# A change to a kernel

A Trainium2 kernel in Tile for eight cores. Each change is traced through the code before it is run; then its result is given, and at the end why.

## The inputs

From the reference program:

~~~python
D_MODEL = 2048
BATCH = 1
SEQ = 256
DEPTH = 1
ATTN_HEADS = 8
HEAD_DIM = 128
ATTN_WIDTH = ATTN_HEADS * HEAD_DIM
CONV_WIDTH = D_MODEL // 2
CONV_K = 3
MOBA_BLOCK = 256
MOBA_TOP_K = 3
QUERY_CHUNK = 64
D_FF = 4 * D_MODEL
PLE_DIM = 256
RMS_EPS = 1e-6
IN_SIZES = (ATTN_WIDTH, ATTN_WIDTH, ATTN_WIDTH, CONV_WIDTH, CONV_WIDTH, CONV_WIDTH, D_MODEL, D_MODEL)
IN_COLS = sum(IN_SIZES)
kernel_name = 'hybrid_moba_shortconv_block'
_drawn_inputs = setup_float32
def setup_float32(seed: int = 0) -> dict:
    key = jax.random.key(0)
    ks = jax.random.split(key, 16)
    f32 = jnp.float32
    def nrm(k, shape, scale):
        return jax.random.normal(k, shape, f32) * scale
    def gain(k, shape):
        return 1.0 + 0.05 * jax.random.normal(k, shape, f32)
    return {
        'x': nrm(ks[0], (BATCH, SEQ, D_MODEL), 1.0),
        'p': nrm(ks[1], (DEPTH, BATCH, SEQ, PLE_DIM), 1.0),
        'g_mix': gain(ks[2], (DEPTH, D_MODEL)),
        'w_in': nrm(ks[3], (DEPTH, D_MODEL, IN_COLS), D_MODEL ** -0.5),
        'g_q': gain(ks[4], (DEPTH, HEAD_DIM)),
        'g_k': gain(ks[5], (DEPTH, HEAD_DIM)),
        'w_conv': nrm(ks[6], (DEPTH, CONV_K, CONV_WIDTH), CONV_K ** -0.5),
        'w_attn_out': nrm(ks[7], (DEPTH, ATTN_WIDTH, D_MODEL), ATTN_WIDTH ** -0.5),
        'w_conv_out': nrm(ks[8], (DEPTH, CONV_WIDTH, D_MODEL), CONV_WIDTH ** -0.5),
        'w_o': nrm(ks[9], (DEPTH, D_MODEL, D_MODEL), D_MODEL ** -0.5),
        'g_mlp': gain(ks[10], (DEPTH, D_MODEL)),
        'w_up': nrm(ks[11], (DEPTH, D_MODEL, D_FF), D_MODEL ** -0.5),
        'w_down': nrm(ks[12], (DEPTH, D_FF, D_MODEL), D_FF ** -0.5),
        'g_ple': gain(ks[13], (DEPTH, D_MODEL)),
        'w_ple_gate': nrm(ks[14], (DEPTH, D_MODEL, D_MODEL), D_MODEL ** -0.5),
        'w_ple_proj': nrm(ks[15], (DEPTH, PLE_DIM, D_MODEL), PLE_DIM ** -0.5),
    }
def setup_float32(seed=0):
    import zlib
    import numpy as np
    out = dict(_drawn_inputs(seed))
    spreads = {}
    factors = {'g_q': 8.0, 'g_k': 8.0, 'g_ple': 23.076}
    for name, (base, spread) in spreads.items():
        noise = np.random.default_rng([zlib.crc32(name.encode()), seed]).standard_normal(out[name].shape)
        drawn = base * np.exp(spread * noise) if base else spread * noise
        out[name] = __import__('jax').numpy.asarray(drawn.astype(out[name].dtype))
    for name, factor in factors.items():
        out[name] = (out[name] * factor).astype(out[name].dtype)
    return out
def setup_inputs():
    return {k: jnp.asarray(v).astype(jnp.bfloat16) for k, v in setup_float32(0).items()}
~~~

## The kernel

This version passes the check below.

~~~python
import concourse.bass as bass
from concourse import mybir
BF = mybir.dt.bfloat16
F32 = mybir.dt.float32
ALU = mybir.AluOpType
ACTF = mybir.ActivationFunctionType
AX = mybir.AxisListType
G = [list(range(8))]
A8 = ("core_a", "core_b", "hbm")
EPS = 1e-6
NEG = -1e30
def input_shard_spec():
    return {
        "w_attn_out": (None, None, A8),
        "w_conv_out": (None, None, A8),
        "w_o": (None, None, A8),
        "w_up": (None, None, A8),
        "w_down": (None, A8, None),
        "w_ple_gate": (None, None, A8),
        "w_ple_proj": (None, None, A8),
        "w_conv": (None, None, A8),
        "g_mlp": (None, A8),
        "g_ple": (None, A8),
    }
def kernel(tc, ins, outs):
    nc = tc.nc
    out = outs[0]
    pid = nc.sync.partition_id()
    pid_a = nc.scalar.partition_id()
    V, S, P, T = nc.vector, nc.scalar, nc.gpsimd, nc.tensor
    SYNC = mybir.DependencyInfo(mybir.DependencyClass.Sync, mybir.DependencyReason.DATA)
    with tc.sbuf_pool(name="w", bufs=1) as wp, tc.sbuf_pool(name="ar", bufs=1) as ar, tc.sbuf_pool(name="sb", bufs=1) as sb, tc.psum_pool(name="ps", bufs=6) as ps, tc.psum_pool(name="pt", bufs=2) as pt:
        uid = [0]
        def tl(shape, dt=F32, pool=sb, tag=None):
            uid[0] += 1
            kw = {"tag": tag} if tag else {}
            return pool.tile(shape, dt, name=f"t{uid[0]}", **kw)
        def at_(off, shape, dt=F32):
            uid[0] += 1
            return ar.tile(shape, dt, name=f"a{uid[0]}", offset=off)
        def mmp(shape, dt=F32):
            uid[0] += 1
            return ps.tile(shape, dt, name=f"m{uid[0]}", tag="mm")
        def smp(shape, dt=F32):
            uid[0] += 1
            return pt.tile(shape, dt, name=f"s{uid[0]}", tag="sm")
        idf = tl([128, 128])
        P.memset(idf[:], 0.0)
        P.affine_select(out=idf[:], in_=idf[:], compare_op=ALU.not_equal, fill=1.0, base=0, pattern=[[-1, 128]], channel_multiplier=1)
        idb = tl([128, 128], BF)
        P.tensor_copy(out=idb[:], in_=idf[:])
        mask = tl([128, 384])
        P.memset(mask[:], 0.0)
        for o in (0, 256):
            P.affine_select(out=mask[:, o:o + 128], in_=mask[:, o:o + 128], compare_op=ALU.is_ge, fill=NEG, base=0, pattern=[[-1, 128]], channel_multiplier=1)
        inv128 = tl([128, 128], BF)
        P.memset(inv128[:], 1.0 / 128)
        epsc = tl([128, 1])
        P.memset(epsc[:], EPS)
        mhalf = tl([128, 2])
        P.memset(mhalf[:], -0.5)
        onec = tl([128, 2], BF)
        P.memset(onec[:], 1.0)
        loads = []
        def load(dst, src, gated=True, eng=None):
            d = (eng or nc.sync).dma_start(out=dst, in_=src)
            if gated:
                if len(loads) >= 2:
                    tc.add_manual_dep(d.ins, loads[-2].ins.name, SYNC, reason="pace")
                loads.append(d)
            return d
        xt = at_(40 * 1024, [128, 2, 2048], BF)
        xv = ins["x"][0].rearrange("(t p) c -> p t c", p=128)
        for q in range(4):
            load(xt[:, :, 512 * q:512 * q + 512], xv[:, :, 512 * q:512 * q + 512], gated=False)
        gr = tl([32, 128], BF)
        P.memset(gr[:], 0.0)
        load(gr[0:16, :], ins["g_mix"][0].rearrange("(k p) -> k p", p=128), False, S)
        load(gr[16:18, :], ins["g_mlp"][0].rearrange("(k p) -> k p", p=128), False, S)
        load(gr[18:20, :], ins["g_ple"][0].rearrange("(k p) -> k p", p=128), False, S)
        load(gr[20:21, :], ins["g_q"][:, :], False, S)
        load(gr[21:22, :], ins["g_k"][:, :], False, S)
        load(gr[22:25, :], ins["w_conv"][0], False, S)
        wz = {}
        def load_z(nm, base, off, w):
            wz[nm] = at_(off * 1024, [128, 16, w], BF)
            load(wz[nm][:], ins["w_in"][0, :, bass.ds(pid * w + base, w)].rearrange("(k p) c -> p k c", p=128))
        for i, nm in enumerate(("q", "k", "v")):
            load_z(nm, 1024 * i, 4 * i, 128)
        xo = tl([128, 2, 256], BF)
        load(xo[:], ins["x"][0, :, bass.ds(pid_a * 256, 256)].rearrange("(t p) c -> p t c", p=128), False, S)
        pn = tl([128, 2, 256], BF)
        load(pn[:], ins["p"][0, 0].rearrange("(t p) c -> p t c", p=128), False, S)
        wpp = tl([128, 2, 256], BF, wp)
        load(wpp[:], ins["w_ple_proj"][0].rearrange("(k p) c -> p k c", p=128), False, S)
        for nm, i in (("cc", 4), ("cx", 5), ("cb", 3)):
            load_z(nm, 1024 * i, 4 * i, 128)
        load_z("ga", 6144, 24, 256)
        load_z("gc", 8192, 32, 256)
        wao = tl([128, 8, 256], BF, wp)
        load(wao[:], ins["w_attn_out"][0].rearrange("(k p) c -> p k c", p=128))
        wco = tl([128, 8, 256], BF, wp)
        load(wco[:], ins["w_conv_out"][0].rearrange("(k p) c -> p k c", p=128))
        wo = tl([128, 16, 256], BF, wp)
        load(wo[:], ins["w_o"][0].rearrange("(k p) c -> p k c", p=128))
        wup = []
        for i in range(8):
            w = tl([128, 2, 1024], BF, wp)
            load(w[:], ins["w_up"][0, 256 * i:256 * i + 256, :].rearrange("(k p) c -> p k c", p=128))
            wup.append(w)
        wdn = []
        for i in range(8):
            w = tl([128, 2048], BF, wp) if i < 6 else at_((32 + 4 * (i - 6)) * 1024, [128, 2048], BF)
            load(w[:], ins["w_down"][0, 128 * i:128 * i + 128, :])
            wdn.append(w)
        wg = at_(24 * 1024, [128, 16, 256], BF)
        load(wg[:], ins["w_ple_gate"][0].rearrange("(k p) c -> p k c", p=128))
        gps = smp([128, 32], BF)
        T.transpose(gps[:], gr[:], idb[0:32, 0:32])
        gT = tl([128, 32])
        V.tensor_copy(out=gT[:], in_=gps[:])
        gqs = tl([128, 1])
        V.tensor_scalar(out=gqs[:], in0=gT[:, 20:21], scalar1=128.0 ** -0.5, scalar2=None, op0=ALU.mult)
        hT = at_(48 * 1024, [128, 16, 256], BF)
        ssx = tl([128, 2, 4])
        junk = tl([128, 512], BF)
        for q in range(4):
            tp = mmp([128, 4, 256], BF)
            for k in range(4):
                for t in range(2):
                    T.transpose(tp[:, k, 128 * t:128 * t + 128], xt[:, t, 512 * q + 128 * k:512 * q + 128 * k + 128], idb[:])
            V.tensor_tensor(out=hT[:, 4 * q:4 * q + 4, :], in0=tp[:], in1=gT[:, 4 * q:4 * q + 4].unsqueeze(2).to_broadcast([128, 4, 256]), op=ALU.mult)
            for t in range(2):
                S.activation(out=junk[:], in_=xt[:, t, 512 * q:512 * q + 512], func=ACTF.Square, accum_out=ssx[:, t, q:q + 1])
        ms = tl([128, 2])
        V.tensor_reduce(out=ms[:], in_=ssx[:], axis=AX.X, op=ALU.add)
        V.tensor_scalar(out=ms[:], in0=ms[:], scalar1=1.0 / 2048, scalar2=EPS, op0=ALU.mult, op1=ALU.add)
        rstd = tl([128, 2])
        P.tensor_tensor(out=rstd[:], in0=ms[:], in1=mhalf[:], op=ALU.pow)
        def bcast_rows(dst, col):
            rep = tl([128, 128], tag="rep")
            V.tensor_copy(out=rep[:], in_=col.to_broadcast([128, 128]))
            bp = smp([128, 128])
            T.matmul(bp[:], rep[:], idf[:], start=True, stop=True)
            V.tensor_copy(out=dst, in_=bp[:])
        rbc = tl([128, 256])
        for t in range(2):
            bcast_rows(rbc[:, 128 * t:128 * t + 128], rstd[:, t:t + 1])
        rbc2 = tl([128, 256])
        V.tensor_tensor(out=rbc2[:], in0=rbc[:], in1=rbc[:], op=ALU.mult)
        def zmm(nm, c0=0, t0=0, tn=256, dst=None):
            p_ = dst if dst is not None else mmp([128, tn])[:]
            for k in range(16):
                T.matmul(p_, wz[nm][:, k, c0:c0 + 128], hT[:, k, t0:t0 + tn], start=(k == 0), stop=(k == 15))
            return p_
        qk = at_(40 * 1024, [128, 2, 256])
        V.tensor_tensor(out=qk[:, 0, :], in0=zmm("q"), in1=rbc[:], op=ALU.mult)
        V.tensor_tensor(out=qk[:, 1, :], in0=zmm("k"), in1=rbc[:], op=ALU.mult)
        sqk = at_(42 * 1024, [128, 2, 256], BF)
        S.activation(out=sqk[:], in_=qk[:], func=ACTF.Square)
        vp = mmp([128, 2, 128])
        for t in range(2):
            for k in range(16):
                T.matmul(vp[:, t, :], hT[:, k, 128 * t:128 * t + 128], wz["v"][:, k, :], start=(k == 0), stop=(k == 15))
        vn = tl([128, 2, 128], BF)
        for t in range(2):
            S.activation(out=vn[:, t, :], in_=vp[:, t, :], func=ACTF.Copy, scale=rstd[:, t:t + 1])
        msp = mmp([128, 512])
        T.matmul(msp[:], inv128[:], sqk[:].rearrange("p a b -> p (a b)"), start=True, stop=True)
        rqk = at_(43 * 1024, [128, 2, 256])
        S.activation(out=rqk[:].rearrange("p a b -> p (a b)"), in_=msp[:], func=ACTF.Ln, bias=epsc[:])
        S.activation(out=rqk[:], in_=rqk[:], func=ACTF.Exp, scale=-0.5)
        qkn = at_(45 * 1024, [128, 2, 256])
        V.scalar_tensor_tensor(out=qkn[:, 0, :], in0=qk[:, 0, :], scalar=gqs[:], in1=rqk[:, 0, :], op0=ALU.mult, op1=ALU.mult)
        V.scalar_tensor_tensor(out=qkn[:, 1, :], in0=qk[:, 1, :], scalar=gT[:, 21:22], in1=rqk[:, 1, :], op0=ALU.mult, op1=ALU.mult)
        cc_p = zmm("cc")
        scp = mmp([128, 384])
        T.matmul(scp[:, 0:128], qkn[:, 0, 0:128], qkn[:, 1, 0:128], start=True, stop=True)
        T.matmul(scp[:, 128:384], qkn[:, 0, 128:256], qkn[:, 1, :], start=True, stop=True)
        sm = at_(0, [128, 384])
        V.tensor_tensor(out=sm[:], in0=scp[:], in1=mask[:], op=ALU.add)
        nm_ = tl([128, 2])
        V.tensor_reduce(out=nm_[:, 0:1], in_=sm[:, 0:128], axis=AX.X, op=ALU.max, negate=True)
        V.tensor_reduce(out=nm_[:, 1:2], in_=sm[:, 128:384], axis=AX.X, op=ALU.max, negate=True)
        pr = at_(1536, [128, 384])
        lsum = tl([128, 2])
        S.activation(out=pr[:, 0:128], in_=sm[:, 0:128], func=ACTF.Exp, bias=nm_[:, 0:1], accum_out=lsum[:, 0:1])
        S.activation(out=pr[:, 128:384], in_=sm[:, 128:384], func=ACTF.Exp, bias=nm_[:, 1:2], accum_out=lsum[:, 1:2])
        cx_p = zmm("cx")
        rl = tl([128, 2])
        V.reciprocal(out=rl[:], in_=lsum[:])
        pb = at_(3072, [128, 384], BF)
        V.tensor_scalar(out=pb[:, 0:128], in0=pr[:, 0:128], scalar1=rl[:, 0:1], scalar2=None, op0=ALU.mult)
        V.tensor_scalar(out=pb[:, 128:384], in0=pr[:, 128:384], scalar1=rl[:, 1:2], scalar2=None, op0=ALU.mult)
        ptp = mmp([128, 3, 128], BF)
        for i in range(3):
            T.transpose(ptp[:, i, :], pb[:, 128 * i:128 * i + 128], idb[:])
        pT = at_(3072 + 768, [128, 3, 128], BF)
        V.tensor_copy(out=pT[:], in_=ptp[:])
        ov = mmp([128, 256])
        T.matmul(ov[:, 0:128], vn[:, 0, :], pT[:, 0, :], start=True, stop=True)
        T.matmul(ov[:, 128:256], vn[:, 0, :], pT[:, 1, :], start=True, stop=False)
        T.matmul(ov[:, 128:256], vn[:, 1, :], pT[:, 2, :], start=False, stop=True)
        at = tl([128, 256], BF)
        S.activation(out=at[:], in_=ov[:], func=ACTF.Copy)
        r1a = tl([128, 8, 256], BF)
        r1c = tl([128, 8, 256], BF)
        r2 = [tl([128, 8, 256], BF) for _ in range(2)]
        r3 = [tl([128, 8, 256], BF) for _ in range(2)]
        r3s = [tl([128, 8, 1]) for _ in range(2)]
        r4 = [[tl([128, 8, 128], BF) for _ in range(2)] for _ in range(2)]
        r5 = [[tl([128, 8, 128], BF) for _ in range(2)] for _ in range(2)]
        r5s = [tl([128, 8, 1]) for _ in range(2)]
        r6 = [tl([128, 8, 256], BF) for _ in range(2)]
        shared = [r1a, r1c, *r2, *r3, *r3s, *r4[0], *r4[1], *r5[0], *r5[1], *r5s, *r6]
        with tc.collective(replica_groups=G, shared_outs=[b[:] for b in shared], sems=len(shared)) as cx:
            slot = {id(b): s for b, s in zip(shared, cx.sems)}
            def gather(dst, src):
                inc = cx.remote_dma_broadcast_einops(dst[:], src, remote_sem=slot[id(dst)], repeat="R p f -> S p R f")
                cx.wait_inc(slot[id(dst)], inc, acquire=[dst[:]])
            def a2a(dst, src):
                inc = cx.remote_dma_broadcast_einops(dst[:], src, remote_sem=slot[id(dst)], rearrange="R p S f -> S p R f")
                cx.wait_inc(slot[id(dst)], inc, acquire=[dst[:]])
            gather(r1a, at[:])
            cb_p = zmm("cb")
            ca = at_(5 * 1024, [128, 256])
            V.tensor_tensor(out=ca[:], in0=cc_p, in1=rbc2[:], op=ALU.mult)
            u = at_(6 * 1024, [128, 258])
            P.memset(u[:, 0:2], 0.0)
            V.tensor_tensor(out=u[:, 2:258], in0=cx_p, in1=ca[:], op=ALU.mult)
            cy = at_(8 * 1024, [128, 256])
            V.tensor_scalar(out=cy[:], in0=u[:, 0:256], scalar1=gT[:, 22:23], scalar2=None, op0=ALU.mult)
            V.scalar_tensor_tensor(out=cy[:], in0=u[:, 1:257], scalar=gT[:, 23:24], in1=cy[:], op0=ALU.mult, op1=ALU.add)
            V.scalar_tensor_tensor(out=cy[:], in0=u[:, 2:258], scalar=gT[:, 24:25], in1=cy[:], op0=ALU.mult, op1=ALU.add)
            cbs = at_(9 * 1024, [128, 256])
            V.tensor_tensor(out=cbs[:], in0=cb_p, in1=rbc[:], op=ALU.mult)
            cv = tl([128, 256], BF)
            V.tensor_tensor(out=cv[:], in0=cbs[:], in1=cy[:], op=ALU.mult)
            gather(r1c, cv[:])
            xop = smp([128, 2, 256], BF)
            for j in range(2):
                for t in range(2):
                    T.transpose(xop[:, j, 128 * t:128 * t + 128], xo[:, t, 128 * j:128 * j + 128], idb[:])
            xoT = tl([128, 2, 256])
            V.tensor_copy(out=xoT[:], in_=xop[:])
            pTp = smp([128, 2, 256], BF)
            for j in range(2):
                for t in range(2):
                    T.transpose(pTp[:, j, 128 * t:128 * t + 128], pn[:, t, 128 * j:128 * j + 128], idb[:])
            pTs = tl([128, 2, 256], BF)
            V.tensor_copy(out=pTs[:], in_=pTp[:])
            pph = tl([128, 2, 256])
            for t in range(2):
                pp = smp([128, 256])
                for k in range(2):
                    T.matmul(pp[:], pTs[:, k, 128 * t:128 * t + 128], wpp[:, k, :], start=(k == 0), stop=(k == 1))
                S.activation(out=pph[:, t, :], in_=pp[:], func=ACTF.Copy, scale=0.5)
            ta = at_(12 * 1024, [128, 2, 256])
            tg = {"ga": ta, "gc": at_(14 * 1024, [128, 2, 256])}
            def gates(h):
                hs = slice(128 * h, 128 * h + 128)
                for nm in ("ga", "gc"):
                    gp = mmp([128, 2, 128])
                    for j in range(2):
                        zmm(nm, 128 * j, 128 * h, 128, gp[:, j, :])
                    gz = tl([128, 2, 128], tag="gz")
                    V.tensor_tensor(out=gz[:], in0=gp[:], in1=rbc[:, hs].unsqueeze(1).to_broadcast([128, 2, 128]), op=ALU.mult)
                    S.activation(out=tg[nm][:, :, hs], in_=gz[:], func=ACTF.Tanh, scale=0.5)
            def outproj(h):
                hs = slice(128 * h, 128 * h + 128)
                parts = []
                for w, r, nm in ((wao, r1a, "ga"), (wco, r1c, "gc")):
                    yp = mmp([128, 2, 128])
                    for j in range(2):
                        for k in range(8):
                            T.matmul(yp[:, j, :], w[:, k, 128 * j:128 * j + 128], r[:, k, hs], start=(k == 0), stop=(k == 7))
                    m = tl([128, 2, 128], tag="m" + nm)
                    V.scalar_tensor_tensor(out=m[:], in0=tg[nm][:, :, hs], scalar=1.0, in1=yp[:], op0=ALU.add, op1=ALU.mult)
                    parts.append(m)
                mg = tl([128, 2, 128], BF)
                V.tensor_tensor(out=mg[:], in0=parts[0][:], in1=parts[1][:], op=ALU.add)
                gather(r2[h], mg[:].rearrange("p a b -> p (a b)"))
            r1T = at_(20 * 1024, [128, 2, 256])
            r1g = at_(22 * 1024, [128, 2, 256])
            def oproj(h):
                hs = slice(128 * h, 128 * h + 128)
                rp = mmp([128, 2, 128])
                for j in range(2):
                    for k in range(16):
                        T.matmul(rp[:, j, :], wo[:, k, 128 * j:128 * j + 128], r2[h][:, k // 2, 128 * (k % 2):128 * (k % 2) + 128], start=(k == 0), stop=(k == 15))
                V.scalar_tensor_tensor(out=r1T[:, :, hs], in0=rp[:], scalar=0.5, in1=xoT[:, :, hs], op0=ALU.mult, op1=ALU.add)
                h2 = tl([128, 2, 128], BF)
                V.tensor_tensor(out=h2[:], in0=r1T[:, :, hs], in1=gT[:, 16:18].unsqueeze(2).to_broadcast([128, 2, 128]), op=ALU.mult)
                gather(r3[h], h2[:].rearrange("p a b -> p (a b)"))
                V.tensor_tensor(out=r1g[:, :, hs], in0=r1T[:, :, hs], in1=gT[:, 18:20].unsqueeze(2).to_broadcast([128, 2, 128]), op=ALU.mult)
                sq = tl([128, 2, 128], BF, tag="sq")
                S.activation(out=sq[:], in_=r1T[:, :, hs], func=ACTF.Square)
                sp = smp([128, 1])
                for j in range(2):
                    T.matmul(sp[:], sq[:, j, :], onec[:, 0:1], start=(j == 0), stop=(j == 1))
                ss = tl([128, 1])
                V.tensor_copy(out=ss[:], in_=sp[:])
                gather(r3s[h], ss[:])
            uT = [at_((16 + 2 * i) * 1024, [128, 8, 128], BF) for i in range(2)]
            r1bc = [tl([128, 128]) for _ in range(2)]
            def rms1(h):
                s_ = tl([128, 1], tag="s1")
                V.tensor_reduce(out=s_[:], in_=r3s[h][:].rearrange("p a b -> p (a b)"), axis=AX.X, op=ALU.add)
                V.tensor_scalar(out=s_[:], in0=s_[:], scalar1=1.0 / 2048, scalar2=EPS, op0=ALU.mult, op1=ALU.add)
                i_ = tl([128, 1], tag="s2")
                V.reciprocal(out=i_[:], in_=s_[:])
                bcast_rows(r1bc[h][:], i_[:, 0:1])
            def up(h):
                for f in range(8):
                    p_ = mmp([128, 128])
                    for k in range(16):
                        T.matmul(p_[:], wup[k // 2][:, k % 2, 128 * f:128 * f + 128], r3[h][:, k // 2, 128 * (k % 2):128 * (k % 2) + 128], start=(k == 0), stop=(k == 15))
                    V.tensor_scalar(out=uT[h][:, f, :], in0=p_[:], scalar1=0.0, scalar2=None, op0=ALU.max)
                    V.tensor_tensor(out=uT[h][:, f, :], in0=uT[h][:, f, :], in1=uT[h][:, f, :], op=ALU.mult)
            def down(h):
                for j in range(2):
                    sd = at_((48 + 4 * h + 2 * j) * 1024, [128, 8, 128], BF)
                    for g in range(2):
                        p_ = mmp([128, 4, 128])
                        for i in range(4):
                            c = 2 * (4 * g + i) + j
                            for f in range(8):
                                T.matmul(p_[:, i, :], wdn[f][:, 128 * c:128 * c + 128], uT[h][:, f, :], start=(f == 0), stop=(f == 7))
                        V.tensor_tensor(out=sd[:, 4 * g:4 * g + 4, :], in0=p_[:], in1=r1bc[h][:].unsqueeze(1).to_broadcast([128, 4, 128]), op=ALU.mult)
                    a2a(r4[h][j], sd[:])
            q0 = [tl([128, 256]) for _ in range(2)]
            r2T = tl([128, 2, 256])
            def reduce2(h):
                hs = slice(128 * h, 128 * h + 128)
                sp = smp([128, 1])
                qp = mmp([128, 256])
                for j in range(2):
                    ap_ = mmp([128, 128])
                    for r in range(8):
                        T.matmul(ap_[:], idb[:], r4[h][j][:, r, :], start=(r == 0), stop=(r == 7))
                    h3 = tl([128, 128], BF)
                    V.scalar_tensor_tensor(out=h3[:], in0=ap_[:], scalar=gT[:, 18 + j:19 + j], in1=r1g[:, j, hs], op0=ALU.mult, op1=ALU.add)
                    gather(r5[h][j], h3[:])
                    V.tensor_tensor(out=r2T[:, j, hs], in0=ap_[:], in1=r1T[:, j, hs], op=ALU.add)
                    sq = tl([128, 128], BF, tag="sq2")
                    S.activation(out=sq[:], in_=r2T[:, j, hs], func=ACTF.Square)
                    T.matmul(sp[:], sq[:], onec[:, 0:1], start=(j == 0), stop=(j == 1))
                ss = tl([128, 1])
                V.tensor_copy(out=ss[:], in_=sp[:])
                gather(r5s[h], ss[:])
                for j in range(2):
                    T.transpose(qp[:, 128 * j:128 * j + 128], r2T[:, j, hs], idf[:])
                V.tensor_tensor(out=q0[h][:], in0=qp[:], in1=pph[:, h, :], op=ALU.add)
            def gate(h):
                gp = mmp([128, 256])
                for j in range(2):
                    for r in range(8):
                        T.matmul(gp[:], r5[h][j][:, r, :], wg[:, 2 * r + j, :], start=(j == 0 and r == 0), stop=(j == 1 and r == 7))
                s_ = tl([128, 1], tag="s1")
                V.tensor_reduce(out=s_[:], in_=r5s[h][:].rearrange("p a b -> p (a b)"), axis=AX.X, op=ALU.add)
                V.tensor_scalar(out=s_[:], in0=s_[:], scalar1=4.0 / 2048, scalar2=4 * EPS, op0=ALU.mult, op1=ALU.add)
                i_ = tl([128, 1], tag="s2")
                P.tensor_tensor(out=i_[:], in0=s_[:], in1=mhalf[:, 0:1], op=ALU.pow)
                t_ = tl([128, 256], tag="gt")
                S.activation(out=t_[:], in_=gp[:], func=ACTF.Tanh, scale=i_[:, 0:1])
                V.tensor_tensor(out=t_[:], in0=t_[:], in1=pph[:, h, :], op=ALU.mult)
                o_ = tl([128, 256], BF)
                V.tensor_tensor(out=o_[:], in0=t_[:], in1=q0[h][:], op=ALU.add)
                gather(r6[h], o_[:])
                nc.sync.dma_start(out=out[0, 128 * h:128 * h + 128, :], in_=r6[h][:].rearrange("p a b -> p (a b)"))
            gates(0)
            outproj(0)
            gates(1)
            oproj(0)
            outproj(1)
            rms1(0)
            up(0)
            oproj(1)
            rms1(1)
            down(0)
            up(1)
            reduce2(0)
            gate(0)
            down(1)
            reduce2(1)
            gate(1)
~~~

## The check

Each version is built for the chip and then run in the instruction-level simulator with its race detector on. The run must end, and the outputs must be finite and agree with the reference within bounds. A version can fail by a data race, a semaphore race, a deadlock, NaN or inf, wrong values, a read of memory that it has not written, or a refusal by the build. The simulator fills memory that was never written with NaN and refuses most reads of bytes that still belong to an earlier tile. Tile gives a tile its slot at its first write; tiles of one tag take their slots in the order in which the code first writes them, while other ready work may be reordered; a deadlock over slots is found when the kernel is built. The race detector takes semaphore waits and drains, with what follows from them, as order. Queue order serves between TensorE's matmuls and transposes, except in the row-tile case below; on another engine it does not order a compute instruction's write after an earlier compute instruction's read, whatever the distance. It also counts as data races, when nothing orders them, two engines on one PSUM bank and 32-partition quadrant, reads included; two matmuls from different row tiles of one tiling mode into one bank and quadrant; and two Pool instructions in which different Q7 cores both read or both write the same 16 partitions, the cores being counted from each operand's start partition. A wait on an engine's compute instruction covers its earlier compute instructions. Most reads of SBUF or PSUM bytes last written under another tensor's name are refused, padding included.

## Change 1, to the kernel above

~~~diff
--- before.py
+++ after.py
@@ -9,6 +9,7 @@
 A8 = ("core_a", "core_b", "hbm")
 EPS = 1e-6
 NEG = -1e30
+DEPTH = 3
 def input_shard_spec():
     return {
         "w_attn_out": (None, None, A8),
@@ -18,7 +19,6 @@
         "w_down": (None, A8, None),
         "w_ple_gate": (None, None, A8),
         "w_ple_proj": (None, None, A8),
-        "w_conv": (None, None, A8),
         "g_mlp": (None, A8),
         "g_ple": (None, A8),
     }
@@ -44,80 +44,71 @@
         def smp(shape, dt=F32):
             uid[0] += 1
             return pt.tile(shape, dt, name=f"s{uid[0]}", tag="sm")
+        half = (pid_a // 2) * 256
+        gr = tl([28, 128], BF)
+        S.dma_start(out=gr[0:16, :], in_=ins["g_mix"][0].rearrange("(k p) -> k p", p=128))
+        S.dma_start(out=gr[16:18, :], in_=ins["g_mlp"][0].rearrange("(k p) -> k p", p=128))
+        S.dma_start(out=gr[18:20, :], in_=ins["g_ple"][0].rearrange("(k p) -> k p", p=128))
+        S.dma_start(out=gr[20:21, :], in_=ins["g_q"][:, :])
+        S.dma_start(out=gr[21:22, :], in_=ins["g_k"][:, :])
+        for j in range(2):
+            S.dma_start(out=gr[22 + 3 * j:25 + 3 * j, :], in_=ins["w_conv"][0, :, bass.ds(half + 128 * j, 128)])
+        loads = []
+        def load(dst, src, eng=None):
+            d = nc.sync.dma_start(out=dst, in_=src)
+            if len(loads) >= DEPTH:
+                tc.add_manual_dep(d.ins, loads[-DEPTH].ins.name, SYNC, reason="pace")
+            loads.append(d)
+            return d
+        xt = at_(40 * 1024, [128, 2, 2048], BF)
+        xv = ins["x"][0].rearrange("(t p) c -> p t c", p=128)
+        for q in range(4):
+            nc.sync.dma_start(out=xt[:, :, 512 * q:512 * q + 512], in_=xv[:, :, 512 * q:512 * q + 512])
         idf = tl([128, 128])
         P.memset(idf[:], 0.0)
         P.affine_select(out=idf[:], in_=idf[:], compare_op=ALU.not_equal, fill=1.0, base=0, pattern=[[-1, 128]], channel_multiplier=1)
         idb = tl([128, 128], BF)
         P.tensor_copy(out=idb[:], in_=idf[:])
-        mask = tl([128, 384])
+        epsc = tl([128, 1])
+        P.memset(epsc[:], EPS)
+        mhalf = tl([128, 1])
+        P.memset(mhalf[:], -0.5)
+        mask = tl([128, 256])
         P.memset(mask[:], 0.0)
-        for o in (0, 256):
-            P.affine_select(out=mask[:, o:o + 128], in_=mask[:, o:o + 128], compare_op=ALU.is_ge, fill=NEG, base=0, pattern=[[-1, 128]], channel_multiplier=1)
+        P.affine_select(out=mask[:, 128:256], in_=mask[:, 128:256], compare_op=ALU.is_ge, fill=NEG, base=0, pattern=[[-1, 128]], channel_multiplier=1)
         inv128 = tl([128, 128], BF)
         P.memset(inv128[:], 1.0 / 128)
-        epsc = tl([128, 1])
-        P.memset(epsc[:], EPS)
-        mhalf = tl([128, 2])
-        P.memset(mhalf[:], -0.5)
         onec = tl([128, 2], BF)
         P.memset(onec[:], 1.0)
-        loads = []
-        def load(dst, src, gated=True, eng=None):
-            d = (eng or nc.sync).dma_start(out=dst, in_=src)
-            if gated:
-                if len(loads) >= 2:
-                    tc.add_manual_dep(d.ins, loads[-2].ins.name, SYNC, reason="pace")
-                loads.append(d)
-            return d
-        xt = at_(40 * 1024, [128, 2, 2048], BF)
-        xv = ins["x"][0].rearrange("(t p) c -> p t c", p=128)
-        for q in range(4):
-            load(xt[:, :, 512 * q:512 * q + 512], xv[:, :, 512 * q:512 * q + 512], gated=False)
-        gr = tl([32, 128], BF)
-        P.memset(gr[:], 0.0)
-        load(gr[0:16, :], ins["g_mix"][0].rearrange("(k p) -> k p", p=128), False, S)
-        load(gr[16:18, :], ins["g_mlp"][0].rearrange("(k p) -> k p", p=128), False, S)
-        load(gr[18:20, :], ins["g_ple"][0].rearrange("(k p) -> k p", p=128), False, S)
-        load(gr[20:21, :], ins["g_q"][:, :], False, S)
-        load(gr[21:22, :], ins["g_k"][:, :], False, S)
-        load(gr[22:25, :], ins["w_conv"][0], False, S)
         wz = {}
-        def load_z(nm, base, off, w):
-            wz[nm] = at_(off * 1024, [128, 16, w], BF)
-            load(wz[nm][:], ins["w_in"][0, :, bass.ds(pid * w + base, w)].rearrange("(k p) c -> p k c", p=128))
-        for i, nm in enumerate(("q", "k", "v")):
-            load_z(nm, 1024 * i, 4 * i, 128)
+        seg0 = (pid % 2) * 3072 + (pid // 2) * 256
+        def load_z(nm, base, off, n=2):
+            wz[nm] = at_(off * 1024, [128, 16, 256], BF)
+            sv = ins["w_in"][0, :, bass.ds(base, 256)].rearrange("(k p) c -> p k c", p=128)
+            m = 16 // n
+            for i in range(n):
+                load(wz[nm][:, m * i:m * i + m, :], sv[:, m * i:m * i + m, :])
+        load_z("s1", seg0 + 1024, 8, 4)
+        load_z("s0", seg0, 0)
+        load_z("s2", seg0 + 2048, 16)
+        load_z("ga", pid * 256 + 6144, 24)
+        load_z("gc", pid * 256 + 8192, 32)
         xo = tl([128, 2, 256], BF)
-        load(xo[:], ins["x"][0, :, bass.ds(pid_a * 256, 256)].rearrange("(t p) c -> p t c", p=128), False, S)
-        pn = tl([128, 2, 256], BF)
-        load(pn[:], ins["p"][0, 0].rearrange("(t p) c -> p t c", p=128), False, S)
-        wpp = tl([128, 2, 256], BF, wp)
-        load(wpp[:], ins["w_ple_proj"][0].rearrange("(k p) c -> p k c", p=128), False, S)
-        for nm, i in (("cc", 4), ("cx", 5), ("cb", 3)):
-            load_z(nm, 1024 * i, 4 * i, 128)
-        load_z("ga", 6144, 24, 256)
-        load_z("gc", 8192, 32, 256)
+        load(xo[:], ins["x"][0, :, bass.ds(pid * 256, 256)].rearrange("(t p) c -> p t c", p=128))
         wao = tl([128, 8, 256], BF, wp)
         load(wao[:], ins["w_attn_out"][0].rearrange("(k p) c -> p k c", p=128))
         wco = tl([128, 8, 256], BF, wp)
         load(wco[:], ins["w_conv_out"][0].rearrange("(k p) c -> p k c", p=128))
         wo = tl([128, 16, 256], BF, wp)
-        load(wo[:], ins["w_o"][0].rearrange("(k p) c -> p k c", p=128))
-        wup = []
-        for i in range(8):
-            w = tl([128, 2, 1024], BF, wp)
-            load(w[:], ins["w_up"][0, 256 * i:256 * i + 256, :].rearrange("(k p) c -> p k c", p=128))
-            wup.append(w)
-        wdn = []
-        for i in range(8):
-            w = tl([128, 2048], BF, wp) if i < 6 else at_((32 + 4 * (i - 6)) * 1024, [128, 2048], BF)
-            load(w[:], ins["w_down"][0, 128 * i:128 * i + 128, :])
-            wdn.append(w)
-        wg = at_(24 * 1024, [128, 16, 256], BF)
-        load(wg[:], ins["w_ple_gate"][0].rearrange("(k p) c -> p k c", p=128))
-        gps = smp([128, 32], BF)
-        T.transpose(gps[:], gr[:], idb[0:32, 0:32])
-        gT = tl([128, 32])
+        for i in range(2):
+            load(wo[:, 8 * i:8 * i + 8, :], ins["w_o"][0, 1024 * i:1024 * i + 1024, :].rearrange("(k p) c -> p k c", p=128))
+        pn = tl([128, 2, 256], BF)
+        load(pn[:], ins["p"][0, 0].rearrange("(t p) c -> p t c", p=128))
+        wpp = tl([128, 2, 256], BF, wp)
+        load(wpp[:], ins["w_ple_proj"][0].rearrange("(k p) c -> p k c", p=128))
+        gps = smp([128, 28], BF)
+        T.transpose(gps[:], gr[:], idb[0:28, 0:28])
+        gT = tl([128, 28])
         V.tensor_copy(out=gT[:], in_=gps[:])
         gqs = tl([128, 1])
         V.tensor_scalar(out=gqs[:], in0=gT[:, 20:21], scalar1=128.0 ** -0.5, scalar2=None, op0=ALU.mult)
@@ -134,77 +125,53 @@
                 S.activation(out=junk[:], in_=xt[:, t, 512 * q:512 * q + 512], func=ACTF.Square, accum_out=ssx[:, t, q:q + 1])
         ms = tl([128, 2])
         V.tensor_reduce(out=ms[:], in_=ssx[:], axis=AX.X, op=ALU.add)
-        V.tensor_scalar(out=ms[:], in0=ms[:], scalar1=1.0 / 2048, scalar2=EPS, op0=ALU.mult, op1=ALU.add)
         rstd = tl([128, 2])
-        P.tensor_tensor(out=rstd[:], in0=ms[:], in1=mhalf[:], op=ALU.pow)
+        S.activation(out=rstd[:], in_=ms[:], func=ACTF.Ln, scale=1.0 / 2048, bias=epsc[:])
+        S.activation(out=rstd[:], in_=rstd[:], func=ACTF.Exp, scale=-0.5)
         def bcast_rows(dst, col):
             rep = tl([128, 128], tag="rep")
             V.tensor_copy(out=rep[:], in_=col.to_broadcast([128, 128]))
             bp = smp([128, 128])
             T.matmul(bp[:], rep[:], idf[:], start=True, stop=True)
             V.tensor_copy(out=dst, in_=bp[:])
+        def zseg(nm, n=2):
+            p_ = mmp([128, 2, 256])
+            m = 16 // n
+            for q in range(n):
+                for j in range(2):
+                    for k in range(m * q, m * q + m):
+                        T.matmul(p_[:, j, :], wz[nm][:, k, 128 * j:128 * j + 128], hT[:, k, :], start=(k == 0 and j == 0), stop=(k == 15 and j == 1))
+            return p_
+        z1 = zseg("s1", 4)
         rbc = tl([128, 256])
         for t in range(2):
             bcast_rows(rbc[:, 128 * t:128 * t + 128], rstd[:, t:t + 1])
-        rbc2 = tl([128, 256])
-        V.tensor_tensor(out=rbc2[:], in0=rbc[:], in1=rbc[:], op=ALU.mult)
-        def zmm(nm, c0=0, t0=0, tn=256, dst=None):
-            p_ = dst if dst is not None else mmp([128, tn])[:]
-            for k in range(16):
-                T.matmul(p_, wz[nm][:, k, c0:c0 + 128], hT[:, k, t0:t0 + tn], start=(k == 0), stop=(k == 15))
-            return p_
-        qk = at_(40 * 1024, [128, 2, 256])
-        V.tensor_tensor(out=qk[:, 0, :], in0=zmm("q"), in1=rbc[:], op=ALU.mult)
-        V.tensor_tensor(out=qk[:, 1, :], in0=zmm("k"), in1=rbc[:], op=ALU.mult)
-        sqk = at_(42 * 1024, [128, 2, 256], BF)
-        S.activation(out=sqk[:], in_=qk[:], func=ACTF.Square)
-        vp = mmp([128, 2, 128])
+        rbb = rbc[:].unsqueeze(1).to_broadcast([128, 2, 256])
+        def norm(zp, gain, off):
+            raw = at_(off, [128, 2, 256])
+            V.tensor_tensor(out=raw[:], in0=zp[:], in1=rbb, op=ALU.mult)
+            sq = at_(off + 2048, [128, 2, 256], BF)
+            S.activation(out=sq[:], in_=raw[:], func=ACTF.Square)
+            mp = mmp([128, 512])
+            T.matmul(mp[:], inv128[:], sq[:].rearrange("p a b -> p (a b)"), start=True, stop=True)
+            rn = at_(off + 3072, [128, 2, 256])
+            rnf = rn[:].rearrange("p a b -> p (a b)")
+            S.activation(out=rnf, in_=mp[:], func=ACTF.Ln, bias=epsc[:])
+            S.activation(out=rnf, in_=rnf, func=ACTF.Exp, scale=-0.5)
+            nn = at_(off + 5120, [128, 2, 256])
+            V.scalar_tensor_tensor(out=nn[:], in0=raw[:], scalar=gain, in1=rn[:], op0=ALU.mult, op1=ALU.mult)
+            return raw, nn
+        z0 = zseg("s0")
+        ccs, kn = norm(z1, gT[:, 21:22], 56 * 1024)
+        vp = mmp([128, 2, 256])
         for t in range(2):
             for k in range(16):
-                T.matmul(vp[:, t, :], hT[:, k, 128 * t:128 * t + 128], wz["v"][:, k, :], start=(k == 0), stop=(k == 15))
-        vn = tl([128, 2, 128], BF)
+                T.matmul(vp[:, t, :], hT[:, k, 128 * t:128 * t + 128], wz["s2"][:, k, :], start=(k == 0), stop=(k == 15))
+        cbs, qn = norm(z0, gqs[:], 64 * 1024)
+        vn = tl([128, 2, 256], BF)
         for t in range(2):
             S.activation(out=vn[:, t, :], in_=vp[:, t, :], func=ACTF.Copy, scale=rstd[:, t:t + 1])
-        msp = mmp([128, 512])
-        T.matmul(msp[:], inv128[:], sqk[:].rearrange("p a b -> p (a b)"), start=True, stop=True)
-        rqk = at_(43 * 1024, [128, 2, 256])
-        S.activation(out=rqk[:].rearrange("p a b -> p (a b)"), in_=msp[:], func=ACTF.Ln, bias=epsc[:])
-        S.activation(out=rqk[:], in_=rqk[:], func=ACTF.Exp, scale=-0.5)
-        qkn = at_(45 * 1024, [128, 2, 256])
-        V.scalar_tensor_tensor(out=qkn[:, 0, :], in0=qk[:, 0, :], scalar=gqs[:], in1=rqk[:, 0, :], op0=ALU.mult, op1=ALU.mult)
-        V.scalar_tensor_tensor(out=qkn[:, 1, :], in0=qk[:, 1, :], scalar=gT[:, 21:22], in1=rqk[:, 1, :], op0=ALU.mult, op1=ALU.mult)
-        cc_p = zmm("cc")
-        scp = mmp([128, 384])
-        T.matmul(scp[:, 0:128], qkn[:, 0, 0:128], qkn[:, 1, 0:128], start=True, stop=True)
-        T.matmul(scp[:, 128:384], qkn[:, 0, 128:256], qkn[:, 1, :], start=True, stop=True)
-        sm = at_(0, [128, 384])
-        V.tensor_tensor(out=sm[:], in0=scp[:], in1=mask[:], op=ALU.add)
-        nm_ = tl([128, 2])
-        V.tensor_reduce(out=nm_[:, 0:1], in_=sm[:, 0:128], axis=AX.X, op=ALU.max, negate=True)
-        V.tensor_reduce(out=nm_[:, 1:2], in_=sm[:, 128:384], axis=AX.X, op=ALU.max, negate=True)
-        pr = at_(1536, [128, 384])
-        lsum = tl([128, 2])
-        S.activation(out=pr[:, 0:128], in_=sm[:, 0:128], func=ACTF.Exp, bias=nm_[:, 0:1], accum_out=lsum[:, 0:1])
-        S.activation(out=pr[:, 128:384], in_=sm[:, 128:384], func=ACTF.Exp, bias=nm_[:, 1:2], accum_out=lsum[:, 1:2])
-        cx_p = zmm("cx")
-        rl = tl([128, 2])
-        V.reciprocal(out=rl[:], in_=lsum[:])
-        pb = at_(3072, [128, 384], BF)
-        V.tensor_scalar(out=pb[:, 0:128], in0=pr[:, 0:128], scalar1=rl[:, 0:1], scalar2=None, op0=ALU.mult)
-        V.tensor_scalar(out=pb[:, 128:384], in0=pr[:, 128:384], scalar1=rl[:, 1:2], scalar2=None, op0=ALU.mult)
-        ptp = mmp([128, 3, 128], BF)
-        for i in range(3):
-            T.transpose(ptp[:, i, :], pb[:, 128 * i:128 * i + 128], idb[:])
-        pT = at_(3072 + 768, [128, 3, 128], BF)
-        V.tensor_copy(out=pT[:], in_=ptp[:])
-        ov = mmp([128, 256])
-        T.matmul(ov[:, 0:128], vn[:, 0, :], pT[:, 0, :], start=True, stop=True)
-        T.matmul(ov[:, 128:256], vn[:, 0, :], pT[:, 1, :], start=True, stop=False)
-        T.matmul(ov[:, 128:256], vn[:, 1, :], pT[:, 2, :], start=False, stop=True)
-        at = tl([128, 256], BF)
-        S.activation(out=at[:], in_=ov[:], func=ACTF.Copy)
-        r1a = tl([128, 8, 256], BF)
-        r1c = tl([128, 8, 256], BF)
+        r1 = [tl([128, 8, 256], BF) for _ in range(2)]
         r2 = [tl([128, 8, 256], BF) for _ in range(2)]
         r3 = [tl([128, 8, 256], BF) for _ in range(2)]
         r3s = [tl([128, 8, 1]) for _ in range(2)]
@@ -212,7 +179,7 @@
         r5 = [[tl([128, 8, 128], BF) for _ in range(2)] for _ in range(2)]
         r5s = [tl([128, 8, 1]) for _ in range(2)]
         r6 = [tl([128, 8, 256], BF) for _ in range(2)]
-        shared = [r1a, r1c, *r2, *r3, *r3s, *r4[0], *r4[1], *r5[0], *r5[1], *r5s, *r6]
+        shared = [*r1, *r2, *r3, *r3s, *r4[0], *r4[1], *r5[0], *r5[1], *r5s, *r6]
         with tc.collective(replica_groups=G, shared_outs=[b[:] for b in shared], sems=len(shared)) as cx:
             slot = {id(b): s for b, s in zip(shared, cx.sems)}
             def gather(dst, src):
@@ -221,22 +188,75 @@
             def a2a(dst, src):
                 inc = cx.remote_dma_broadcast_einops(dst[:], src, remote_sem=slot[id(dst)], rearrange="R p S f -> S p R f")
                 cx.wait_inc(slot[id(dst)], inc, acquire=[dst[:]])
-            gather(r1a, at[:])
-            cb_p = zmm("cb")
-            ca = at_(5 * 1024, [128, 256])
-            V.tensor_tensor(out=ca[:], in0=cc_p, in1=rbc2[:], op=ALU.mult)
-            u = at_(6 * 1024, [128, 258])
-            P.memset(u[:, 0:2], 0.0)
-            V.tensor_tensor(out=u[:, 2:258], in0=cx_p, in1=ca[:], op=ALU.mult)
-            cy = at_(8 * 1024, [128, 256])
-            V.tensor_scalar(out=cy[:], in0=u[:, 0:256], scalar1=gT[:, 22:23], scalar2=None, op0=ALU.mult)
-            V.scalar_tensor_tensor(out=cy[:], in0=u[:, 1:257], scalar=gT[:, 23:24], in1=cy[:], op0=ALU.mult, op1=ALU.add)
-            V.scalar_tensor_tensor(out=cy[:], in0=u[:, 2:258], scalar=gT[:, 24:25], in1=cy[:], op0=ALU.mult, op1=ALU.add)
-            cbs = at_(9 * 1024, [128, 256])
-            V.tensor_tensor(out=cbs[:], in0=cb_p, in1=rbc[:], op=ALU.mult)
-            cv = tl([128, 256], BF)
-            V.tensor_tensor(out=cv[:], in0=cbs[:], in1=cy[:], op=ALU.mult)
-            gather(r1c, cv[:])
+            cand = [tl([128, 2, 256], BF) for _ in range(2)]
+            xTp = smp([128, 2, 256], BF)
+            for j in range(2):
+                for t in range(2):
+                    T.transpose(xTp[:, j, 128 * t:128 * t + 128], vn[:, t, 128 * j:128 * j + 128], idb[:])
+            u = at_(0, [128, 2, 258])
+            P.memset(u[:, :, 0:2], 0.0)
+            cy = at_(2560, [128, 2, 256])
+            def conv():
+                V.tensor_tensor(out=u[:, :, 2:258], in0=xTp[:], in1=ccs[:], op=ALU.mult)
+                for j in range(2):
+                    V.tensor_scalar(out=cy[:, j], in0=u[:, j, 0:256], scalar1=gT[:, 22 + 3 * j:23 + 3 * j], scalar2=None, op0=ALU.mult)
+                    for i in (1, 2):
+                        V.scalar_tensor_tensor(out=cy[:, j], in0=u[:, j, i:i + 256], scalar=gT[:, 22 + 3 * j + i:23 + 3 * j + i], in1=cy[:, j], op0=ALU.mult, op1=ALU.add)
+                for h in range(2):
+                    hs = slice(128 * h, 128 * h + 128)
+                    V.tensor_tensor(out=cand[h][:, 1].rearrange("p (a b) -> p a b", a=2), in0=cbs[:, :, hs], in1=cy[:, :, hs], op=ALU.mult)
+            par = nc.vector.partition_id() % 2
+            def attend(h):
+                nk = 128 * (h + 1)
+                sp = mmp([128, 2, nk])
+                for j in range(2):
+                    T.matmul(sp[:, j, :], qn[:, j, 128 * h:128 * h + 128], kn[:, j, 0:nk], start=True, stop=True)
+                sm = at_(8192 + 1024 * h, [128, 2, nk])
+                V.tensor_tensor(out=sm[:], in0=sp[:], in1=mask[:, 256 - nk:256].unsqueeze(1).to_broadcast([128, 2, nk]), op=ALU.add)
+                nm_ = tl([128, 2])
+                V.tensor_reduce(out=nm_[:], in_=sm[:], axis=AX.X, op=ALU.max, negate=True)
+                ls = tl([128, 2])
+                for j in range(2):
+                    S.activation(out=sm[:, j, :], in_=sm[:, j, :], func=ACTF.Exp, bias=nm_[:, j:j + 1], accum_out=ls[:, j:j + 1])
+                rl = tl([128, 2])
+                V.reciprocal(out=rl[:], in_=ls[:])
+                pb = at_(6144 + 512 * h, [128, 2, nk], BF)
+                for j in range(2):
+                    V.tensor_scalar(out=pb[:, j, :], in0=sm[:, j, :], scalar1=rl[:, j:j + 1], scalar2=None, op0=ALU.mult)
+                tp = mmp([128, 2, nk], BF)
+                for j in range(2):
+                    for i in range(h + 1):
+                        T.transpose(tp[:, j, 128 * i:128 * i + 128], pb[:, j, 128 * i:128 * i + 128], idb[:])
+                pT = at_(4608 + 512 * h, [128, 2, nk], BF)
+                V.tensor_copy(out=pT[:], in_=tp[:])
+                ov = mmp([128, 256])
+                for j in range(2):
+                    for i in range(h + 1):
+                        T.matmul(ov[:, 128 * j:128 * j + 128], vn[:, i, 128 * j:128 * j + 128], pT[:, j, 128 * i:128 * i + 128], start=(i == 0), stop=(i == h))
+                S.activation(out=cand[h][:, 0], in_=ov[:], func=ACTF.Copy)
+            def pay(h):
+                pay = tl([128, 256], BF)
+                V.tensor_copy(out=pay[:], in_=cand[h][:, bass.ds(par, 1)].rearrange("p a b -> p (a b)"))
+                gather(r1[h], pay[:])
+            attend(0)
+            conv()
+            pay(0)
+            attend(1)
+            pay(1)
+            wup = []
+            for i in range(4):
+                w = tl([128, 16, 256], BF, wp) if i < 3 else at_(56 * 1024, [128, 16, 256], BF)
+                for q in range(2):
+                    load(w[:, 8 * q:8 * q + 8, :], ins["w_up"][0, 1024 * q:1024 * q + 1024, 256 * i:256 * i + 256].rearrange("(k p) c -> p k c", p=128))
+                wup.append(w)
+            wdn = []
+            for i in range(8):
+                w = tl([128, 2048], BF, wp) if i < 3 else at_((0, 4, 32, 36, 64)[i - 3] * 1024, [128, 2048], BF)
+                load(w[:], ins["w_down"][0, 128 * i:128 * i + 128, :])
+                wdn.append(w)
+            wg = at_(24 * 1024, [128, 16, 256], BF)
+            for i in range(2):
+                load(wg[:, 8 * i:8 * i + 8, :], ins["w_ple_gate"][0, 1024 * i:1024 * i + 1024, :].rearrange("(k p) c -> p k c", p=128))
             xop = smp([128, 2, 256], BF)
             for j in range(2):
                 for t in range(2):
@@ -262,18 +282,19 @@
                 for nm in ("ga", "gc"):
                     gp = mmp([128, 2, 128])
                     for j in range(2):
-                        zmm(nm, 128 * j, 128 * h, 128, gp[:, j, :])
+                        for k in range(16):
+                            T.matmul(gp[:, j, :], wz[nm][:, k, 128 * j:128 * j + 128], hT[:, k, hs], start=(k == 0), stop=(k == 15))
                     gz = tl([128, 2, 128], tag="gz")
                     V.tensor_tensor(out=gz[:], in0=gp[:], in1=rbc[:, hs].unsqueeze(1).to_broadcast([128, 2, 128]), op=ALU.mult)
                     S.activation(out=tg[nm][:, :, hs], in_=gz[:], func=ACTF.Tanh, scale=0.5)
             def outproj(h):
                 hs = slice(128 * h, 128 * h + 128)
                 parts = []
-                for w, r, nm in ((wao, r1a, "ga"), (wco, r1c, "gc")):
+                for i, (w, nm) in enumerate(((wao, "ga"), (wco, "gc"))):
                     yp = mmp([128, 2, 128])
                     for j in range(2):
                         for k in range(8):
-                            T.matmul(yp[:, j, :], w[:, k, 128 * j:128 * j + 128], r[:, k, hs], start=(k == 0), stop=(k == 7))
+                            T.matmul(yp[:, j, :], w[:, k, 128 * j:128 * j + 128], r1[h][:, 2 * (k // 2) + i, 128 * (k % 2):128 * (k % 2) + 128], start=(k == 0), stop=(k == 7))
                     m = tl([128, 2, 128], tag="m" + nm)
                     V.scalar_tensor_tensor(out=m[:], in0=tg[nm][:, :, hs], scalar=1.0, in1=yp[:], op0=ALU.add, op1=ALU.mult)
                     parts.append(m)
@@ -310,26 +331,39 @@
                 i_ = tl([128, 1], tag="s2")
                 V.reciprocal(out=i_[:], in_=s_[:])
                 bcast_rows(r1bc[h][:], i_[:, 0:1])
-            def up(h):
+            def up(h, f):
+                p_ = mmp([128, 128])
+                for k in range(16):
+                    T.matmul(p_[:], wup[f // 2][:, k, 128 * (f % 2):128 * (f % 2) + 128], r3[h][:, k // 2, 128 * (k % 2):128 * (k % 2) + 128], start=(k == 0), stop=(k == 15))
+                rl = tl([128, 128], tag="relu%d" % (f % 2))
+                S.activation(out=rl[:], in_=p_[:], func=ACTF.Relu)
+                V.tensor_tensor(out=uT[h][:, f, :], in0=rl[:], in1=rl[:], op=ALU.mult)
+            def scale_a2a(h, j, tiles):
+                sd = at_((48 + 4 * h + 2 * j) * 1024, [128, 8, 128], BF)
+                for g in range(2):
+                    V.tensor_tensor(out=sd[:, 4 * g:4 * g + 4, :], in0=tiles[g][:], in1=r1bc[h][:].unsqueeze(1).to_broadcast([128, 4, 128]), op=ALU.mult)
+                a2a(r4[h][j], sd[:])
+            def down0():
+                ts = [[mmp([128, 4, 128]) for _ in range(2)] for _ in range(2)]
                 for f in range(8):
-                    p_ = mmp([128, 128])
-                    for k in range(16):
-                        T.matmul(p_[:], wup[k // 2][:, k % 2, 128 * f:128 * f + 128], r3[h][:, k // 2, 128 * (k % 2):128 * (k % 2) + 128], start=(k == 0), stop=(k == 15))
-                    V.tensor_scalar(out=uT[h][:, f, :], in0=p_[:], scalar1=0.0, scalar2=None, op0=ALU.max)
-                    V.tensor_tensor(out=uT[h][:, f, :], in0=uT[h][:, f, :], in1=uT[h][:, f, :], op=ALU.mult)
-            def down(h):
-                for j in range(2):
-                    sd = at_((48 + 4 * h + 2 * j) * 1024, [128, 8, 128], BF)
+                    for j in range(2):
+                        for g in range(2):
+                            for i in range(4):
+                                c = 2 * (4 * g + i) + j
+                                T.matmul(ts[j][g][:, i, :], wdn[f][:, 128 * c:128 * c + 128], uT[0][:, f, :], start=(f == 0 and i == 0), stop=(f == 7 and i == 3))
+                for j in range(2):
+                    scale_a2a(0, j, ts[j])
+            def down1():
+                for j in range(2):
+                    ts = [mmp([128, 4, 128]) for _ in range(2)]
                     for g in range(2):
-                        p_ = mmp([128, 4, 128])
                         for i in range(4):
                             c = 2 * (4 * g + i) + j
                             for f in range(8):
-                                T.matmul(p_[:, i, :], wdn[f][:, 128 * c:128 * c + 128], uT[h][:, f, :], start=(f == 0), stop=(f == 7))
-                        V.tensor_tensor(out=sd[:, 4 * g:4 * g + 4, :], in0=p_[:], in1=r1bc[h][:].unsqueeze(1).to_broadcast([128, 4, 128]), op=ALU.mult)
-                    a2a(r4[h][j], sd[:])
-            q0 = [tl([128, 256]) for _ in range(2)]
-            r2T = tl([128, 2, 256])
+                                T.matmul(ts[g][:, i, :], wdn[f][:, 128 * c:128 * c + 128], uT[1][:, f, :], start=(f == 0), stop=(f == 7))
+                    scale_a2a(1, j, ts)
+            q0 = [at_((10 + i) * 1024, [128, 256]) for i in range(2)]
+            r2T = at_(8 * 1024, [128, 2, 256])
             def reduce2(h):
                 hs = slice(128 * h, 128 * h + 128)
                 sp = smp([128, 1])
@@ -370,17 +404,19 @@
                 nc.sync.dma_start(out=out[0, 128 * h:128 * h + 128, :], in_=r6[h][:].rearrange("p a b -> p (a b)"))
             gates(0)
             outproj(0)
+            oproj(0)
             gates(1)
-            oproj(0)
             outproj(1)
+            oproj(1)
             rms1(0)
-            up(0)
-            oproj(1)
             rms1(1)
-            down(0)
-            up(1)
+            for c in range(4):
+                for h in range(2):
+                    for f in (2 * c, 2 * c + 1):
+                        up(h, f)
+            down0()
             reduce2(0)
             gate(0)
-            down(1)
+            down1()
             reduce2(1)
             gate(1)
~~~

### Trace

1. Hunks in order.
 - `DEPTH = 3`: pacing distance.
 - Spec: `w_conv` no longer sharded.
 - Prologue: `gr` is [28,128] with no memset; `load` always uses the SP queue; `mask` is [128,256]; `mhalf` is [128,1]; `w_in` arrives as `s0`,`s1`,`s2` of 256 columns at 0, 8K, 16K; `wo` is split; `wup`/`wdn`/`wg` loads move down.
 - `rstd` comes from Ln and Exp; `zseg` and `norm` are new (tag "mm"; arena 56K and 64K).
 - `r1` is two per-half gathers replacing `r1a`,`r1c`.
 - `cand`, `conv`, `attend`, `pay` are new, with a `par` register on VectorE.
 - `outproj` indexes `r1[h]`; `up` is per column block with tags relu0/relu1; `down0` holds four banks; `q0`,`r2T` move into the arena; final order changes.

2. Is `gr` fully written without the memset? Rows 0:16, 16:18, 18:20, 20, 21, then `gr[22 + 3 * j:25 + 3 * j, :]` gives 22:25 and 25:28. All 28 rows are written. The transpose uses `idb[0:28, 0:28]` into [128,28] bf16: an even count with unit step, so the paired 2-byte transpose writes described in the Trainium skill's PSUM page stay aligned. `w_conv` is whole, [1,3,1024]; the columns start at `half + 128 * j`, core 7: 768 and 896. In bounds.

3. Column segments. `seg0 = (pid % 2) * 3072 + (pid // 2) * 256`. Core 0: q at 0, k at 1024, v at 2048. Core 1: 3072 (cb), 4096 (cc), 5120 (cx). Core 6: 768, 1792, 2816, heads 6 and 7. Core 7: 3840, 4864, 5888, ending at 6144. This agrees with the old indices cb=3, cc=4, cx=5. `pid` is the SP register and `load` issues on SP; `half` uses the scalar register on S. Each matches its engine.

4. PSUM flags in `zseg`: `start=(k == 0 and j == 0)`. The tile is 2×256×4 = 2048 bytes, one bank. For n=4: q=0, j=0, k=0 clears the bank's bits; j=1, k=0 finds its columns clear and overwrites; q=1 adds to both; q=3 ends at k=15. Could a second start clear an open group? There is none. `down0` likewise: 4×128×4 = 2048 bytes, start only at f=0, i=0; i=1..3 overwrite at f=0, then everything adds to f=7. The PSUM page names exactly this idiom as safe for disjoint columns. In `vp`, `ov`, `gates` and `down1` the groups are consecutive, so a later start meets only finished groups.

5. `norm`: `raw` 2048, `sq` 1024, `rn` 2048, `nn` 2048 bytes from `off`: 56K to 63K and 64K to 71K. The mean-square matmul is 512 fp32 columns, one bank. `rbc` is written by `bcast_rows` before `rbb` is read. `ms` no longer includes EPS, but Ln takes `bias=epsc[:]` and `scale=1.0 / 2048`, so `rstd` is equivalent. Odd cores normalise convolution data and even cores convolve attention data; both are finite, and eps guards the Ln.

6. Attention, h=0: nk=128, `mask[:, 128:256]`, causal. h=1: nk=256, `mask[:, 0:256]`, zero block then causal block, right for queries 128..255. `sp` is 2048 bytes at most. `ov[:, 128j..]` sums vn block i against pT block i, start at i=0, stop at i=h. `tp` is fully written before the copy. MOBA_BLOCK equals SEQ, so plain causal attention still serves.

7. Convolution: `xTp` transposes cx·rstd, times `ccs`=cc·rbc. Taps `gT[:, 22+3j+i]` with `u[:, j, i:i+256]` keep the old alignment. The memset supplies columns 0:2. The multiply has only one PSUM input. Both halves of `cand[h][:, 1]` are written by `conv()`, and `cand[h][:, 0]` by `attend(h)`, before `pay(h)` reads `bass.ds(par, 1)`. Either parity reads written bytes. Inside `pay` the local name shadows the function without harm.

8. Gather layout: attention head k lives on core 2(k//2), column 128(k%2); convolution block k on core 2(k//2)+1. `r1[h][:, 2 * (k // 2) + i, ...]` gives k=0: slot 0/1; k=3: slot 2/3, column 128; k=7: slot 6/7. Right. The shared list is still 20 buffers with one semaphore each.

9. Arena overlaps. 0–8K: `s0`, then `u` 0–2064, `cy` 2560–4608, `pT` 4608–5120 and 5120–6144, `pb` 6144–6656 and 6656–7680, then `wdn[3]`, `wdn[4]`. 8–16K: `s1`, then `sm` 8192–9216 and 9216–11264, `r2T` 8–10K, `q0` 10–12K, `ta` 12K, tanh gc 14K. 16–24K: `s2`, then `uT`, `r1T`, `r1g`. 48–56K: `hT`, then four `sd`. 56–64K: k-norm tiles, then `wup[3]`. 64–68K: part of q-norm, then `wdn[7]`. No simultaneously needed pair overlaps.

10. Can the early-coded loads deadlock? `wdn[5]`,`wdn[6]` take gc's 32–40K and `wg` takes ga's, so they wait for `gates(1)`. That needs `hT`, gates' weights, and, in code order, `oproj(0)` with `wo`, `xo`, `r1`, `r2`; all those loads precede `wup` in the pacing chain. `wup[3]` waits on attend and conv, which need only earlier loads. No load waits on a later one, so no cycle appears.

11. PSUM slots: `down0` holds four of six "mm" tiles, first written in order ts[0][0], ts[0][1], ts[1][0], ts[1][1]. Earlier `up` banks are freed by ACT reading into `rl`. In `reduce2`, `ap_` needs slots freed after the scaling. "sm": `xTp` is freed by `conv()` without needing another "sm" tile. Each bank has one reading engine after TensorE.

12. MLP: `wup[i][:, 8q+kk]` holds row 1024q+128kk+p, matching `r3` index k//2, column 128(k%2). f=7 reads wup[3], columns 128:256. Relu then square is the same function. `r3[1]` exists before the interleaved `up`, since `oproj(1)` now precedes it.

13. Space: `wp` falls from 73K to 53K, the arena grows from 56K to 71K, and `sb` gains `cand`, `pay` and relu but loses `q0`, `r2T`, `rbc2`. The total falls.

14. Weighing: no fault was found. The riskiest new access is the register-indexed VectorE read of `cand[h][:, bass.ds(par, 1)]`, closed by both halves being written in `attend(h)` and `conv()` before it. Remaining doubt lies in register expressions such as `//` and `%`, whose builder support is not printed. The forecast is a pass.

Verdict before the run: it passes the check (chance of passing: 82 in 100).

### Result

The version passed the check.

## Why change 1 passed

A near version deadlocked:

~~~text
concourse.bass_interp.DeadlockException: Deadlock detected!
Tile a53_346 (needed by I-347, InstTensorTensor from kernel.py::166) is waiting for a slot of tag 'offset=57344 bytes=2048 bufs=1 align_bytes=32' of pool 'ar' (bufs=1); live tiles on the bytes of that tag's free slots: a24_185.
Tile a88_434 (needed by I-435, InstMemset from kernel.py::211) is waiting for a slot of tag 'offset=0 bytes=2080 bufs=1 align_bytes=32' of pool 'ar' (bufs=1); live tiles on the bytes of that tag's free slots: a28_194.
[cut]
~~~

From that version to this one (the hunks that bear on the fault; 3 others are left out):

~~~diff
--- before.py
+++ after.py
@@ -107,18 +107,4 @@
         wpp = tl([128, 2, 256], BF, wp)
         load(wpp[:], ins["w_ple_proj"][0].rearrange("(k p) c -> p k c", p=128))
-        wup = []
-        for i in range(4):
-            w = tl([128, 16, 256], BF, wp) if i < 3 else at_(56 * 1024, [128, 16, 256], BF)
-            for q in range(2):
-                load(w[:, 8 * q:8 * q + 8, :], ins["w_up"][0, 1024 * q:1024 * q + 1024, 256 * i:256 * i + 256].rearrange("(k p) c -> p k c", p=128))
-            wup.append(w)
-        wdn = []
-        for i in range(8):
-            w = tl([128, 2048], BF, wp) if i < 3 else at_((0, 4, 32, 36, 64)[i - 3] * 1024, [128, 2048], BF)
-            load(w[:], ins["w_down"][0, 128 * i:128 * i + 128, :])
-            wdn.append(w)
-        wg = at_(24 * 1024, [128, 16, 256], BF)
-        for i in range(2):
-            load(wg[:, 8 * i:8 * i + 8, :], ins["w_ple_gate"][0, 1024 * i:1024 * i + 1024, :].rearrange("(k p) c -> p k c", p=128))
         gps = smp([128, 28], BF)
         T.transpose(gps[:], gr[:], idb[0:28, 0:28])
@@ -254,5 +241,21 @@
             attend(0)
             conv()
+            pay(0)
             attend(1)
+            pay(1)
+            wup = []
+            for i in range(4):
+                w = tl([128, 16, 256], BF, wp) if i < 3 else at_(56 * 1024, [128, 16, 256], BF)
+                for q in range(2):
+                    load(w[:, 8 * q:8 * q + 8, :], ins["w_up"][0, 1024 * q:1024 * q + 1024, 256 * i:256 * i + 256].rearrange("(k p) c -> p k c", p=128))
+                wup.append(w)
+            wdn = []
+            for i in range(8):
+                w = tl([128, 2048], BF, wp) if i < 3 else at_((0, 4, 32, 36, 64)[i - 3] * 1024, [128, 2048], BF)
+                load(w[:], ins["w_down"][0, 128 * i:128 * i + 128, :])
+                wdn.append(w)
+            wg = at_(24 * 1024, [128, 16, 256], BF)
+            for i in range(2):
+                load(wg[:, 8 * i:8 * i + 8, :], ins["w_ple_gate"][0, 1024 * i:1024 * i + 1024, :].rearrange("(k p) c -> p k c", p=128))
             xop = smp([128, 2, 256], BF)
             for j in range(2):
~~~

The riskiest place is the arena, where late weights reuse bytes of earlier intermediates: `wup[3]` takes `at_(56 * 1024, ...)`, the bytes of `raw` in `norm(z1, ..., 56 * 1024)`, and `wdn[3]` takes offset 0, where `u` also lies. A tile gets its slot at its first write, so whichever writes first holds those bytes until its last reader is done.

In the passing version the loops that load `wup`, `wdn` and `wg` stand after `pay(1)`. The norm tiles and `u` come first in code, and the weights follow when those tiles are released.

The near version had the loops before the transpose of `gr`. Its message shows the reverse order of ownership: a53_346 (TensorTensor, 2048 bytes at 57344 = 56K, which fits `raw`) waits on live a24_185, and a88_434 (Memset, 2080 bytes at 0, `u`'s 2064 rounded up to a multiple of 32) waits on a28_194. The helpers number the tiles in the order of their calls (`uid`): counted with the loops in that place, 24 is `wup[3]`, 28 is `wdn[3]`, 53 is `raw` of `norm(z1, ...)` and 88 is `u`. The two weight tiles are read only in `up`, `down0` and `down1`, which need the attention and convolution results, which need `raw` and `u`: a cycle. Slot at first write comes from the check text, and the message confirms that the weight tiles, which come first in code there, held those bytes. The build ended there, so nothing reached a chip. The start-flag edits are not what the message names.

The trace in hindsight. The forecast was right. Step 10 came nearest: it traced `wup[3]` behind `attend` and `conv` and found no load waiting on a later one. It did not say that the position of the loops after `pay(1)` is what keeps this true, and step 14 named the register read as riskiest instead. Step 11, "`ap_` needs slots freed after the scaling", is false: `down0` holds four of the six "mm" slots, leaving two. The recounted offsets, the 73K and 53K of `wp`, the 71K arena and the 20 shared buffers agree with the code. The builder support for `//` and `%` on registers, left open in step 14, is settled for the build and the simulator by the pass.

To carry over. When a change moves loads whose tiles share arena bytes with earlier intermediates, check that each load comes after the first writes of the tiles that must own those bytes first.
